# A change to a kernel

A Trainium2 kernel in Tile for eight cores. Each change is traced through the code before it is run; then its result is given, and at the end why.

## The inputs

From the reference program:

~~~python
D_MODEL = 1024
BATCH = 1
SEQ = 1024
DEPTH = 2
GRID_W = 64
CTX_LEN = 256
MIX_WIDTH = D_MODEL
N_MIXERS = 4
GROUP_WIDTH = MIX_WIDTH // N_MIXERS
HEAD_DIM = 64
RWKV_HEADS = GROUP_WIDTH // HEAD_DIM
DECAY_LORA = 64
ICLR_LORA = 64
GATE_LORA = 128
READ_COLS = GATE_LORA + GROUP_WIDTH
STATE_COLS = 2 * GROUP_WIDTH + 2 * DECAY_LORA + 2 * ICLR_LORA
RWKV_COLS = READ_COLS + STATE_COLS
POOL_WINDOWS = (2, 4, 8, 16)
POOL_GROUP_DIM = GROUP_WIDTH // len(POOL_WINDOWS)
FOURIER_GROUPS = 4
FOURIER_GROUP_DIM = GROUP_WIDTH // FOURIER_GROUPS
CONV_WIDTH = 31
N_IN = RWKV_COLS + GROUP_WIDTH + GROUP_WIDTH + 2 * GROUP_WIDTH
D_FF = -(-8 * D_MODEL // (3 * 256)) * 256
RMS_EPS = 1e-6
GN_EPS = 64e-5
LN_EPS = 1e-5
POS_BASE = 10000.0
kernel_name = 'hybrid_rwkv7_pool_fnet_conformer_dit'
~~~

The reference program's inputs, by name, type and shape, before any split over the cores:

~~~text
x: bfloat16 [1, 1024, 1024]
c: bfloat16 [1, 1024]
ctx: bfloat16 [1, 256, 1024]
c_ctx: bfloat16 [1024]
w_mod: bfloat16 [2, 1024, 6144]
b_mod: bfloat16 [2, 6144]
norm1_g: bfloat16 [2, 1024]
norm2_g: bfloat16 [2, 1024]
w_in: bfloat16 [2, 1024, 2176]
w_out: bfloat16 [2, 1024, 1024]
rwkv_mu_prev: bfloat16 [2, 1152]
rwkv_mu_next: bfloat16 [2, 1152]
rwkv_w0: bfloat16 [2, 2, 256]
rwkv_w2: bfloat16 [2, 2, 64, 256]
rwkv_a0: bfloat16 [2, 2, 256]
rwkv_a2: bfloat16 [2, 2, 64, 256]
rwkv_g2: bfloat16 [2, 128, 256]
rwkv_k_k: bfloat16 [2, 256]
rwkv_k_a: bfloat16 [2, 256]
rwkv_r_k: bfloat16 [2, 4, 64]
rwkv_gn_w: bfloat16 [2, 256]
rwkv_gn_b: bfloat16 [2, 256]
pool_w: bfloat16 [2, 4, 64, 64]
pool_scale: bfloat16 [2, 256]
fourier_w: bfloat16 [2, 256, 256]
conv_dw_w: bfloat16 [2, 31, 256]
conv_dw_b: bfloat16 [2, 256]
conv_ln_g: bfloat16 [2, 256]
conv_ln_b: bfloat16 [2, 256]
conv_pw: bfloat16 [2, 256, 256]
ffn_w_in: bfloat16 [2, 1024, 5632]
ffn_w_out: bfloat16 [2, 2816, 1024]
final_norm_g: bfloat16 [1024]
~~~

## The kernel

This version passes the check below. Parts that the changes do not touch are left out, as marked.

~~~python
import math
import numpy as np
import ml_dtypes
import concourse.bass as bass
import concourse.tile as tile
from concourse import mybir
BF = mybir.dt.bfloat16
F32 = mybir.dt.float32
I32 = mybir.dt.int32
A = mybir.AluOpType
AF = mybir.ActivationFunctionType
AX = mybir.AxisListType.X
PSUM = bass.MemoryType.PSUM
GROUP = [list(range(8))]
ALL = ("core_a", "core_b", "hbm")
HEAD = ("core_a", "core_b")
NPBF = ml_dtypes.bfloat16
CDEC = math.exp(-0.5) * 0.5
def input_shard_spec():
    return {
        "x": (None, ALL, None),
        "ctx": (None, ALL, None),
        "w_mod": (None, None, ALL),
        "rwkv_w2": (None, "hbm", None, HEAD),
        "rwkv_a2": (None, "hbm", None, HEAD),
        "rwkv_w0": (None, "hbm", HEAD),
        "rwkv_a0": (None, "hbm", HEAD),
        "rwkv_k_k": (None, HEAD),
        "rwkv_k_a": (None, HEAD),
        "rwkv_r_k": (None, HEAD, None),
    }
class Pack:
    def __init__(self, lead):
        self.lead, self.cols, self.n = lead, {}, 0
        self.parts = []
    def add(self, name, arr):
        arr = np.asarray(arr, dtype=np.float64)
        self.cols[name] = (self.n, arr.shape[-1])
        self.n += arr.shape[-1]
        self.parts.append(arr)
    def array(self, dt):
        return np.ascontiguousarray(np.concatenate(self.parts, axis=-1).astype(dt))
def make_consts():
    i = np.arange(128)
    eye = np.eye(128)
    cm = Pack(())
    cm.add("ident", eye)
    cm.add("o1024", np.full((128, 1), 1 / 1024))
    cm.add("o256", np.full((128, 1), 1 / 256))
    cm.add("bo64", np.stack([(i < 64) / 64, (i >= 64) / 64], 1))
    cm.first = cm.n
    cm.add("one", np.ones((128, 1)))
    cm.add("bd16", (i[:, None] // 16 == i[None] // 16))
    same64 = (i[:, None] // 64 == i[None] // 64)
    ang = 2 * np.pi * ((i[:, None] % 64) * (i[None] % 64) % 64) / 64
    cm.add("cd", np.where(same64, np.cos(ang), 0) / 8)
    cm.add("sd", np.where(same64, np.sin(ang), 0) / 8)
    cen = np.eye(64) - 1 / 64
    for hh in range(2):
        m = np.zeros((128, 128))
        m[0:64, 64 * hh:64 * hh + 64] = cen
        cm.add("cy%d" % hh, m)
    for hh in range(2):
        m = np.zeros((128, 128))
        m[64:128, 64 * hh:64 * hh + 64] = np.eye(64)
        cm.add("cb%d" % hh, m)
    for a, b in ((2, 2), (1, 2), (0, 1), (0, 2)):
        cm.add("d%d%d" % (a, b), np.diag(np.where(i < 64, a, b)))
    cm.add("lnc", eye - 1 / 256)
    cm.add("lno", -np.ones((128, 128)) / 256)
    cm.add("fold", np.eye(16)[i % 16])
    dp = Pack((2,))
    before = np.stack([i[:, None] < i[None], i[:, None] > i[None]])
    eq = np.stack([eye, eye]).astype(bool)
    after = before.transpose(0, 2, 1)
    blk = lambda n: (i[:, None] // n == i[None] // n)[None]
    dp.add("excl", before)
    dp.add("incl", before | eq)
    dp.add("rest", after)
    dp.add("m_rb", before | eq)
    dp.add("m_ak", before)
    dp.add("m_rk", before | eq)
    dp.add("pt", before & blk(16))
    dp.add("o32", before & blk(32) & ~blk(16))
    dp.add("o64", before & blk(64) & ~blk(32))
    dp.add("o128", before & ~blk(64))
    dp.add("p", after & blk(16))
    cp = Pack((8,))
    t = np.arange(1024)
    full = 2 * np.pi * (np.outer(t, t) % 1024) / 1024
    tc_ = np.arange(256)
    fullc = 2 * np.pi * (np.outer(tc_, tc_) % 256) / 256
    sl = lambda f, n: np.stack([f[:, n * s:n * s + n].reshape(8, n, n).transpose(1, 0, 2).reshape(n, 8 * n) for s in range(8)])
    cp.add("ctx", sl(np.cos(full) / 32, 128))
    cp.add("stx", sl(-np.sin(full) / 32, 128))
    slc = lambda f: np.stack([f[:, 32 * s:32 * s + 32].reshape(2, 128, 32).transpose(1, 0, 2).reshape(128, 64) for s in range(8)])
    cp.add("ctc", slc(np.cos(fullc) / 16))
    cp.add("stc", slc(-np.sin(fullc) / 16))
    fp = Pack((8,))
    omega = 1.0 / (10000.0 ** (np.arange(256, dtype=np.float32) / np.float32(256)))
    enc = lambda p: np.concatenate([np.sin(p[:, None] * omega), np.cos(p[:, None] * omega)], 1)
    er = enc(np.arange(16).astype(np.float32))
    fp.add("posr", np.stack([er[2 * s:2 * s + 2].T.reshape(4, 128, 2).transpose(1, 0, 2).reshape(128, 8) for s in range(8)]))
    inv = np.zeros((8, 128, 2, 192))
    for s in range(8):
        for j in range(2):
            for hf in range(2):
                hw = (1, 2, 4, 8)[2 * j + hf]
                for base, T, n, o in ((128 * s, 1024, 128, 0), (32 * s, 256, 32, 160)):
                    tt = base + np.arange(n)
                    c = (np.clip(tt + hw, 0, T) - np.clip(tt - hw, 0, T)) + (np.clip(tt + hw + 1, 0, T) - np.clip(tt - hw + 1, 0, T))
                    inv[s, 64 * hf:64 * hf + 64, j, o:o + n] = 1.0 / c
    ec = enc(np.arange(64).astype(np.float32))
    fp.add("posc", np.broadcast_to(ec.T.reshape(4, 128, 64).transpose(1, 0, 2).reshape(128, 256), (8, 128, 256)))
    fc = Pack((8,))
    fc.add("invc", inv.reshape(8, 128, 384))
    return cm, dp, cp, fp, fc
class Bank:
    def __init__(self, nc, t):
        self.nc, self.t, self.seen = nc, t, set()
    def mm(self, out, lhsT, rhs, key=0):
        first = key not in self.seen
        self.seen.add(key)
        if first:
            self.last = self.nc.tensor.matmul(out, lhsT, rhs, start=True, stop=True)
        else:
            self.last = self.nc.tensor.matmul(out, lhsT, rhs, start=False, stop=True, skip_group_check=True)
        return self.last
class Weights:
    def __init__(self, nc, pool, bufs):
        self.nc, self.pool, self.bufs = nc, pool, bufs
        self.units, self.tiles, self.issued, self.used = [], [], 0, 0
    def add(self, shape, loads):
        self.units.append((shape, loads))
    def issue(self, upto):
        while self.issued < min(upto, len(self.units)):
            shape, loads = self.units[self.issued]
            flat = self.pool.tile([128, 4096], BF, tag="w", bufs=self.bufs, name="w%d" % self.issued)
            n = int(np.prod(shape))
            v = flat[:, 0:n].rearrange("p (k n) -> p k n", k=shape[0])
            for dst, src in loads:
                self.nc.sync.dma_start(out=dst(v), in_=src)
            self.tiles.append(v)
            self.issued += 1
    def fill(self, hold=0, limit=10 ** 9):
        self.issue(min(self.used + self.bufs - hold, limit))
    def next(self):
        self.used += 1
        assert self.used <= self.issued
        return self.tiles[self.used - 1]
DBG = None
class Done(Exception):
    pass
def kernel(tc, ins, outs):
    nc = tc.nc
    with tc.tile_pool(name="sb", bufs=1) as sb, tc.tile_pool(name="ps", bufs=1, space=PSUM) as pp:
        try:
            body(tc, nc, ins, outs, sb, pp)
        except Done:
            pass
def body(tc, nc, ins, outs, sb, pp):
    V, S, T, P = nc.vector, nc.scalar, nc.tensor, nc.gpsimd
    cm, dp, cp, fp, fc = make_consts()
    def dbg(name, ap):
        if DBG != name:
            return
        n = ap.free_size() if hasattr(ap, "free_size") else int(np.prod(ap.shape[1:]))
        p = ap.shape[0]
        tmp = sb.tile([128, 4096], BF, tag="w", bufs=8, name="dbg")[:, 0:n]
        V.memset(tmp[:], 0.0)
        o = tmp[0:p, :]
        if len(ap.shape) == 3:
            o = o.rearrange("p (a b) -> p a b", a=ap.shape[1])
        if len(ap.shape) == 4:
            o = o.rearrange("p (a b c) -> p a b c", a=ap.shape[1], b=ap.shape[2])
        V.tensor_copy(o, ap)
        nc.sync.dma_start(out=outs[0][:, 0:n], in_=tmp[:])
        raise Done()
    def tl(shape, dt=BF, tag=None, bufs=1):
        return sb.tile(shape, dt, tag=tag, name=tag, bufs=bufs)
    cur = ["ps"]
    def bank(tag=None, dt=F32):
        tag = tag or cur[0]
        t = pp.tile([128, 512 if dt == F32 else 1024], dt, tag=tag, name=tag, bufs={"acc": 2, "mx": 2, "ps": 4}[tag])
        return Bank(nc, t)
    pid = nc.partition_id()
    dd = pid % 2
    hh = pid // 2
    warm = tl([128, 512], tag="rtmp")
    V.memset(warm[:], 0.0)
    wb = bank("mx")
    for _ in range(20):
        wb.mm(wb.t[:], warm[:, 0:128], warm[:])
    cmt = tl([128, cm.n], tag="cm")
    cmd = nc.inline_tensor(cm.array(NPBF), name="c_cm")
    nc.sync.dma_start(out=cmt[:, 0:cm.first], in_=cmd[:, 0:cm.first])
    ccr = tl([16, 128], tag="ccr")
    nc.sync.dma_start(out=ccr[0:8, :], in_=ins["c"][0].rearrange("(a b) -> a b", a=8))
    nc.sync.dma_start(out=ccr[8:16, :], in_=ins["c_ctx"].rearrange("(a b) -> a b", a=8))
    ws = Weights(nc, sb, 8)
    full = lambda v: v
    kp = lambda a: a.rearrange("(k p) n -> p k n", p=128)
    def add_mod(l):
        for u in range(2):
            ws.add((8, 384), [(full, kp(ins["w_mod"][l, :, 384 * u:384 * u + 384]))])
    def add_win(l):
        for o, n in ((128, 512), (640, 512), (0, 128), (1152, 512), (1664, 512)):
            ws.add((8, n), [(full, kp(ins["w_in"][l, :, o:o + n]))])
    def add_rest(l):
        for u in range(2):
            ws.add((8, 512), [(full, kp(ins["w_out"][l, :, 512 * u:512 * u + 512]))])
        for u in range(11):
            ws.add((8, 512), [
                ((lambda v: v[:, :, 0:256]), kp(ins["ffn_w_in"][l, :, 256 * u:256 * u + 256])),
                ((lambda v: v[:, :, 256:512]), kp(ins["ffn_w_in"][l, :, 2816 + 256 * u:2816 + 256 * u + 256]))])
        for u in range(6):
            n = min(4, 22 - 4 * u)
            ws.add((n, 1024), [(full, kp(ins["ffn_w_out"][l, 512 * u:512 * u + 128 * n, :]))])
    add_mod(0)
    add_win(0)
# ... lines 221 to 223 left out
    LIM = len(ws.units)
    add_rest(1)
    ws.issue(1)
    xin = tl([128, 1024], tag="ta")
    nc.sync.dma_start(out=xin[:], in_=ins["x"][0])
    cin = tl([32, 1024], tag="tta")
    nc.sync.dma_start(out=cin[:], in_=ins["ctx"][0])
    fpt = tl([128, fp.n], F32, tag="fp")
    nc.sync.dma_start(out=fpt[:], in_=nc.inline_tensor(fp.array(np.float32), name="c_fp")[bass.ds(pid, 1)].rearrange("o p n -> (o p) n"))
    ws.issue(2)
    vrow = tl([64, 2, 128], tag="hc")
    vrow2 = tl([22, 2, 128], tag="csq")
# ... lines 236 to 240 left out
    for name, n in (("b_mod", 48), ("norm1_g", 8), ("norm2_g", 8), ("rwkv_gn_w", 2), ("rwkv_gn_b", 2), ("pool_scale", 2),
                    ("conv_dw_b", 2), ("conv_ln_g", 2), ("conv_ln_b", 2)):
        vt = vrow[r:r + n, :, :] if r < 64 else vrow2[r - 64:r - 64 + n, :, :]
        vecs.append((vt, ins[name].rearrange("l (a b) -> a l b", a=n)))
        r += n
    vecs.append((vrow2[12:20, 0, :], ins["final_norm_g"].rearrange("(a b) -> a b", a=8)))
    for o, i in vecs[0:3]:
        nc.sync.dma_start(out=o, in_=i)
    smalls = []
    for w, name in enumerate(("rwkv_mu_prev", "rwkv_mu_next")):
# ... lines 251 to 255 left out
    def small_loads(n):
        for o, i in smalls[:n]:
            nc.sync.dma_start(out=o, in_=i)
        del smalls[:n]
    small_loads(6)
# ... lines 261 to 263 left out
    def late_loads(part):
        ds_ = lambda name, pack, dt, i: nc.inline_tensor(pack.array(dt), name=name)[bass.ds(i, 1)].rearrange("o p n -> (o p) n")
        if part == 0:
            nc.sync.dma_start(out=cmt[:, cm.first:], in_=cmd[:, cm.first:])
        elif part == 1:
            nc.sync.dma_start(out=dpt[:], in_=ds_("c_dp", dp, NPBF, dd))
        else:
            nc.sync.dma_start(out=fct[:], in_=ds_("c_fc", fc, np.float32, pid))
            nc.sync.dma_start(out=cpt[:], in_=ds_("c_cp", cp, NPBF, pid))
    scr = tl([1, 4], tag="scr")
    def fence(ap):
        return tc.issue_after(nc.sync.dma_start(out=scr[0:1, 0:2], in_=ap).ins)
    def pick(pack, t):
        def get(name):
            o, n = pack.cols[name]
            return t[:, o:o + n]
        return get
    CM, DP, CP, FP, FC = pick(cm, cmt), pick(dp, dpt), pick(cp, cpt), pick(fp, fpt), pick(fc, fct)
    ident = CM("ident")
    ccz = bank(dt=BF)
    T.transpose(ccz.t[:, 0:16], ccr[:], ident[0:16, 0:16])
    cth = tl([128, 16], F32, tag="cth")
# ... lines 286 to 290 left out
    h = tl([128, 8, 160], F32, tag="h")
    xp = bank(dt=BF)
    xpv = xp.t[:].rearrange("p (k t) -> p k t", k=8)
    for k in range(8):
        T.transpose(xpv[:, k, :], xin[:, 128 * k:128 * k + 128], ident)
    cpz = bank(dt=BF)
    cpv = cpz.t[:, 0:256].rearrange("p (k t) -> p k t", k=8)
    for k in range(8):
# ... lines 299 to 310 left out
    muq = muv[:, 0:72].rearrange("p (l n) -> p l n", l=4)
    vb = bank(dt=BF)
    for l in range(2):
        T.transpose(vb.t[:, 64 * l:64 * l + 64], vrow[:, l, :], ident[0:64, 0:64])
    V.tensor_copy(vec[:, :, 0:64], vb.t[:, 0:128].rearrange("p (l n) -> p l n", l=2))
    def vec_late():
        vb = bank("acc", dt=BF)
        for l in range(2):
            T.transpose(vb.t[:, 128 * l:128 * l + 22], vrow2[:, l, :], ident[0:22, 0:22])
        V.tensor_copy(vec[:, :, 64:86], vb.t[:, 0:256].rearrange("p (l n) -> p l n", l=2)[:, :, 0:22])
    modp, mdt = [], []
    mod_done = []
    def modulation(l, mw):
        mb = bank()
        for u in range(2):
            w = mw[u]
            for j in range(3):
# ... lines 328 to 330 left out
                yield
        ms = tl([128, 12], F32, tag="ms", bufs=2)
        V.tensor_copy(ms[:], mb.t[:, 0:12])
        if l == 0:
            with fence(ms[0:1, 0:1].bitcast(BF)):
                ws.issue(4)
                prep_dma(0)
                ws.issue(6)
                late_loads(0)
                small_loads(20)
        md = tl([128, 8, 12], F32, tag="md%d" % l)
        with tc.collective(replica_groups=GROUP, shared_outs=[md[:]], sems=1) as cc:
            (r1,) = cc.sems
            inc = cc.remote_dma_broadcast_einops(md[:], ms[:], remote_sem=r1, repeat="R p f -> S p R f")
            cc.wait_inc(r1, inc, acquire=[md[:]])
        mdt.append(md)
        mp = tl([128, 48, 2], F32, tag="mp%d" % l)
# ... lines 348 to 358 left out
    def shift_coefs():
        vb = bank("acc", dt=BF)
        T.transpose(vb.t[:, 0:74], murow[:], ident[0:74, 0:74])
        for l in range(2):
# ... lines 363 to 365 left out
        def musel(dst, lo, idx):
            src = muq[lo:lo + 64, :, bass.ds(idx, 1)] if not isinstance(idx, int) else muq[lo:lo + 64, :, idx:idx + 1]
            for l in range(2):
                V.tensor_copy(m3[lo:lo + 64, l, dst, 0:3:2].unsqueeze(2), src[:, l:4:2, :])
# ... lines 370 to 382 left out
    def newton(m, n, tag):
        y = tl([128, n], F32, tag=tag + "y", bufs=2)
        t = tl([128, n], F32, tag=tag + "t", bufs=2)
        V.tensor_scalar(t[:].bitcast(I32), m.bitcast(I32), 1, -1, A.logical_shift_right, A.bitwise_xor)
        mg = magic[:, 0:1].broadcast_to([128, n])
        V.tensor_tensor(y[:].bitcast(I32), t[:].bitcast(I32), mg, A.add)
        for _ in range(2):
            V.tensor_tensor(t[:], y[:], y[:], A.mult)
            V.scalar_tensor_tensor(t[:], t[:], -0.5, m, A.mult, A.mult)
            V.scalar_tensor_tensor(y[:], t[:], 1.5, y[:], A.add, A.mult)
        return y
    EPS = (1e-6, 64e-5)
# ... lines 395 to 397 left out
    def sqrt_next(ins):
        with tc.issue_after(ins):
            S.activation(epst[:, 2:3], epst[:, 0:1], AF.Sqrt)
    def busy(b, n, ins):
        if b is not None:
            with tc.issue_after(ins.ins):
                for _ in range(n):
                    T.matmul(b.t[:, 0:128], ident, ident, start=True, stop=True)
    def rstd(sqs, col, n, eps, tag="rs", idle=None):
        b = bank()
        for i, s in enumerate(sqs):
# ... lines 409 to 411 left out
            if i % 2:
                busy(idle, 3 if i < len(sqs) - 1 else 8, last_mm)
        tot = max(col(i)[2] for i in range(len(sqs))) + n
        m = tl([128, tot], F32, tag=tag + "m", bufs=2)
        if eps in EPS:
            S.activation(m[:], b.t[:, 0:tot], AF.Sqrt, bias=epst[:, EPS.index(eps):EPS.index(eps) + 1])
            y = tl([128, tot], F32, tag=tag + "y", bufs=2)
            V.reciprocal(y[:], m[:])
            return y
# ... lines 421 to 423 left out
    def spread(b, y, cols, ctx=True, stride=0):
        n = y.shape[1]
        hl = tl([128, 2, 8], tag="hl", bufs=2)
        V.tensor_copy(hl[:, 0, 0:n], y[:])
        hl_ins[0] = V.tensor_tensor(hl[:, 1, 0:n], y[:], hl[:, 0, 0:n], A.subtract).ins
        for cx, cc, o, half in cols:
            p, w = (slice(0, 128), 128) if not half else (slice(64 * half - 64, 64 * half), 64)
            for t in range(2):
                b.mm(b.t[p, o:o + 128], hl[:, t, cx:cx + 1].broadcast_to([128, w]), ident, key=half)
                if ctx:
                    b.mm(b.t[p, o + 128:o + 160], hl[:, t, cc:cc + 1].broadcast_to([128, w]), ident[:, 96:128], key=half)
        return b.last
    def norm(mod, l, which, nt, out):
# ... lines 437 to 444 left out
        for a in range(4):
            V.tensor_tensor(hn[:, 2 * a:2 * a + 2, 0:nt], h[:, 2 * a:2 * a + 2, 0:nt],
                            b.t[:, 0:nt].unsqueeze(1).broadcast_to([128, 2, nt]), A.mult)
            for k in (2 * a, 2 * a + 1):
                sh, sc = 8 * which + k, 8 * which + 8 + k
                if k % 2:
                    V.tensor_scalar(out[:, k, 0:128], hn[:, k, 0:128], mod[:, sc, 0:1], mod[:, sh, 0:1], A.mult, A.add)
                else:
                    S.activation(out[:, k, 0:128], hn[:, k, 0:128], AF.Identity, bias=mod[:, sh, 0:1], scale=mod[:, sc, 0:1])
                if nt > 128:
# ... lines 455 to 485 left out
    def prep_dma(l):
        q = nc.sync
        q.dma_start(out=bdl[0:64, 0:64], in_=ins["rwkv_w2"][l, 0])
        q.dma_start(out=bdl[64:65, 0:64], in_=ins["rwkv_w0"][l])
        q.dma_start(out=bdl[64:65, 64:128], in_=ins["rwkv_a0"][l])
        q.dma_start(out=a2r[64:128, :], in_=ins["rwkv_a2"][l, 0])
        q.dma_start(out=bc[:, 0, :], in_=ins["rwkv_k_a"][l:l + 1, :].broadcast_to([128, 64]))
        q.dma_start(out=bc[:, 1, :], in_=ins["rwkv_r_k"][l].broadcast_to([128, 64]))
        q.dma_start(out=wf[:], in_=kp(ins["fourier_w"][l]))
    def prep_dma2(l):
        q = nc.sync
        for g in range(2):
            o = 64 * g
            q.dma_start(out=bdp[o:o + 64, :, o:o + 64], in_=ins["pool_w"][l, g:4:2].rearrange("g c d -> c g d"))
        q.dma_start(out=pw[:], in_=kp(ins["conv_pw"][l]))
        q.dma_start(out=g2[:], in_=ins["rwkv_g2"][l])
    def prep_dve(l):
# ... lines 503 to 505 left out
        def diag(out, p, n, coef):
            w = n.stop - n.start
            V.tensor_tensor(out, ident[p, n].unsqueeze(1).broadcast_to([p.stop - p.start, 3, w]),
                            coef.unsqueeze(2).broadcast_to([p.stop - p.start, 3, w]), A.mult)
        m3k = tl([128, 3], F32, tag="m3k", bufs=2)
        V.tensor_scalar(m3k[hi, :], m3[hi, l, 0, :], muv[hi, 72 + l:73 + l], None, A.mult)
        diag(d0[lo, :, 0:64], lo, lo, m3[lo, l, 0, :])
# ... lines 513 to 520 left out
    def prep_cw(l, j):
        if True:
            ct = sb.tile([128, 4096], BF, tag="w", bufs=ws.bufs, name="cw")[:, 0:3968].rearrange("p (t c) -> p t c", t=31)
            cf = cvec[:, l, :].rearrange("p (t j) -> p t j", j=2)[:, :, j]
            for t0 in range(0, 31, 8):
                n = min(8, 31 - t0)
                P.tensor_tensor(ct[:, t0:t0 + n], ident.unsqueeze(1).broadcast_to([128, n, 128]),
                                cf[:, t0:t0 + n].unsqueeze(2).broadcast_to([128, n, 128]), A.mult)
        return ct
    def prep_four():
        for k in range(2):
            b = bank()
            b.mm(b.t[:, 0:256], CM("cd"), wf[:, k, :])
            b.mm(b.t[:, 256:512], CM("sd"), wf[:, k, :])
            S.activation(gfo[:, k, :], b.t[:], AF.Copy)
    sqrt_next(cth_i)
    for _ in modulation(0, [ws.next(), ws.next()]):
        pass
    mod0_last = mod_done[0]
    acc_rng = ((0, 3), (3, 6), (6, 8))
    SEG = ((1, 0, 2), (259, 2, 6), (259 + 512, 6, 10))
    tilecol = lambda i: 1 + 128 * i if i < 2 else 259 + 128 * (i - 2)
    for l in range(2):
        last = l == 1
        nt = 128 if last else 160
        mod = modp[l]
        hm = tl([128, 8, 160], tag="hm")
# ... lines 548 to 559 left out
        sbuf = tl([128, 8, 3, 160], tag="xt")
        sv = sbuf[:].rearrange("p (h d) b t -> p h d b t", d=2)
        P.memset(sbuf[64:128, :, 2, :], 0.0)
        w = ws.next()
        wv = w.rearrange("p k (two h c) -> p k h two c", two=2, h=4)
        for j in range(2):
# ... lines 566 to 571 left out
            V.tensor_copy(sv[:, 2 * j:2 * j + 2, 1, 0, :], sv[:, 2 * j:2 * j + 2, 0, 0, :])
        w = ws.next()
        wv = w[:, :, 256:512].rearrange("p k (two d c) -> p k d two c", two=2, d=2)
        b = bank()
# ... lines 576 to 582 left out
        for j in range(2):
# ... lines 584 to 588 left out
            V.tensor_copy(sv[0:64, 2 * j:2 * j + 2, 1, 2, :], sv[0:64, 2 * j:2 * j + 2, 0, 2, :])
        with tc.collective(replica_groups=GROUP, shared_outs=[seq[:]], sems=1) as cc:
            (r1,) = cc.sems
            i1 = cc.remote_dma_broadcast_einops(seq[:, :, 259:1283].rearrange("p b (r t) -> p b r t", r=8), sbuf[:, :, :, 0:128],
                                                remote_sem=r1, rearrange="R p S b t -> S p b R t")
            i2 = cc.remote_dma_broadcast_einops(seq[:, :, 1:257].rearrange("p b (r t) -> p b r t", r=8), sbuf[:, :, :, 128:160],
                                                remote_sem=r1, rearrange="R p S b t -> S p b R t")
            cw.append(prep_cw(l, 1))
            cc.wait_inc(r1, i1 + i2, acquire=[seq[:]])
        if l == 0:
            with fence(seq[0:1, 0, 259:261]):
                late_loads(1)
                ws.issue(7)
                late_loads(2)
                prep_dma2(0)
        def uput(j, psum):
            S.activation(uh[:, j, 16:144], psum[:, 0:128], AF.Copy)
            if not last:
                V.tensor_copy(uh[:, j, 176:208], psum[:, 128:160])
        cur[0] = "mx"
        w = ws.next()
        b = bank()
        for k in range(8):
            b.mm(b.t[:, 0:nt], w[:, k, :], hm[:, k, 0:nt])
        uput(0, b.t)
        w = ws.next()
        uf = tl([128, 2, 160], tag="uf")
        for m in range(4):
# ... lines 617 to 619 left out
            if m < 2:
                uput(1 + m, b.t)
            else:
                S.activation(uf[:, m - 2, 0:nt], b.t[:, 0:nt], AF.Copy)
        cur[0] = "ps"
        def columns2():
            if l == 0:
                prep_four()
            w = ws.next()
            for j in range(2):
                ba, bb = bank("acc"), bank("acc")
# ... lines 631 to 652 left out
            pqa = sb.tile([128, 4096], BF, tag="w", bufs=ws.bufs, name="pqa")[:].rearrange("p (r f) -> p r f", r=8)
            with tc.collective(replica_groups=GROUP, shared_outs=[edo[:], pqa], sems=1) as cc:
                (r1,) = cc.sems
                i1 = cc.remote_dma_broadcast_einops(edo[:, 1:9, 0:64 * (5 if last else 6)], ed[:, 0:5 if last else 6, :].rearrange("p j t -> p (j t)"),
                                                    remote_sem=r1, repeat="R p f -> S p R f")
                i1 = i1 + cc.remote_dma_broadcast_einops(pqa, pq[:], remote_sem=r1, repeat="R p f -> S p R f")
                cc.wait_inc(r1, i1, acquire=[edo[:], pqa])
            lf = edo[:, bass.ds(pid, 1), 0:320].rearrange("p o (j s e t) -> p (o j) s e t", j=5, s=2, e=2)
            rt = edo[:, bass.ds(pid + 2, 1), 0:320].rearrange("p o (j s e t) -> p (o j) s e t", j=5, s=2, e=2)
            for s, (o, n) in enumerate(((0, 128), (160, 32))):
                P.tensor_copy(uh[:, :, o:o + 16], lf[:, :, s, 1, :])
# ... lines 664 to 666 left out
        if last:
            pqa, pool_after = columns2()
        nx = 128 if last else 192
        segs = ((0, 0, 128),) if last else ((0, 0, 128), (160, 128, 32))
        bview = lambda b: b.t[:, 0:320].rearrange("p (j t) -> p j t", j=2)[:, :, 0:nt]
        for c, i0, i1 in SEG:
# ... lines 673 to 678 left out
        for i in range(0, 10, 2):
# ... lines 680 to 687 left out
            if i in (2, 6):
                S.activation(rkv[:, i:i + 2].rearrange("p s a c -> p (s a c)"), b.t[:], AF.Copy)
            else:
                V.tensor_copy(rkv[:, i:i + 2].rearrange("p s a c -> p (s a c)"), b.t[:])
        rr, kraw, kk, vv = (rkv[:, :, a, :] for a in range(4))
# ... lines 693 to 758 left out
        with fence(pqa[0:1, 0, 0:2]):
            ws.fill(hold=3)
        ycat = tl([128, 8, 160], tag="ycat")
        with tc.issue_after(pool_after):
# ... lines 763 to 771 left out
        def acc_of(m):
            a = next(a for a, (x, z) in enumerate(acc_rng) if x <= m < z)
            return accs[a], accs[a].t[:, 160 * (m - acc_rng[a][0]):160 * (m - acc_rng[a][0]) + nt]
        def wout(ks, m):
            a, o = acc_of(m)
            for k in ks:
                a.mm(o, wo[m // 4][:, k, 128 * (m % 4):128 * (m % 4) + 128], ycat[:, k, 0:nt])
            return a.last
        def mixers():
# ... lines 781 to 827 left out
            for j in range(2):
                for k in range(2):
                    b.mm(b.t[:, 160 * j:160 * j + nt], CM("lnc") if j == k else CM("lno"), hc[:, k, 0:nt])
            csq = tl([128, 2, 160], tag="csq")
            if last:
# ... lines 833 to 884 left out
            dbg("ycat%d" % l, ycat[:, 2:8, 0:nt])
            ws.fill()
        mw = [ws.next(), ws.next()] if l == 0 else None
        def late():
            wo.extend([ws.next(), ws.next()])
            accs.extend([bank("acc"), bank("acc"), bank("mx")])
            for m in range(8):
                wout(range(2, 8), m)
                yield
        filler = mixers()
        def step(n=1):
            for _ in range(n):
                cur[0] = "mx"
                next(filler, None)
                cur[0] = "ps"
        ft = tl([128, 5, 4, 128], tag="seq")
        for p0 in range(0, 5, 2):
            n = min(2, 5 - p0)
            b = bank(dt=BF)
            for p in range(n):
                for a in range(4):
                    T.transpose(b.t[:, 512 * p + 128 * a:512 * p + 128 * a + 128],
                                tm[:, a, 2 * (p0 + p):2 * (p0 + p) + 2, :].rearrange("p i c -> p (i c)"), ident)
            (S.activation if p0 != 2 else V.tensor_copy)(ft[:, p0:p0 + n].rearrange("p a k t -> p (a k t)"), b.t[:, 0:512 * n],
                                                        *((AF.Copy,) if p0 != 2 else ()))
        rx = tl([128, 10, 4, 128], tag="rm")
        rm = rx[:, :, 1:4, :]
# ... lines 912 to 941 left out
        GR = ((0, 4), (4, 8), (8, 10))
        tags = ["ps", "ps", "acc"]
        cnt = [0]
        def item(tag, mms, add=None):
            o = tl([128, 10, 128], tag=tag)
            for gi, (i0, i1) in enumerate(GR):
                b = bank(tags[cnt[0] % len(tags)])
                cnt[0] += 1
                for i in range(i0, i1):
                    for lt, rh in mms(i) + ([(ident, add[:, i])] if add is not None and gi != 1 else []):
                        b.mm(b.t[:, 128 * (i - i0):128 * (i - i0) + 128], lt, rh)
                src = b.t[:, 0:128 * (i1 - i0)].rearrange("p (i t) -> p i t", t=128)
                if gi != 1:
                    S.activation(o[:, i0:i1], src, AF.Copy)
                elif add is None:
                    V.tensor_copy(o[:, i0:i1], src)
                else:
                    V.tensor_tensor(o[:, i0:i1], src, add[:, i0:i1], A.add)
            return o
        def small(rhs, add, lhs):
            o = tl([128, 10, 16], tag="tc", bufs=2)
            b = bank(tags[cnt[0] % len(tags)])
            cnt[0] += 1
            for i in range(10):
                b.mm(b.t[:, 16 * i:16 * i + 16], lhs(i), rhs(i))
            V.tensor_tensor(o[:], b.t[:, 0:160].rearrange("p (i c) -> p i c", c=16), add, A.add)
            return o
# ... lines 969 to 990 left out
        for i0, i1 in GR:
            n = i1 - i0
            tml = V.tensor_tensor(Tm[:, i0:i1].rearrange("p i (b c) -> p i b c", c=16), tcm[:, i0:i1].unsqueeze(2).broadcast_to([128, n, 8, 16]),
                            CM("bd16").rearrange("p (b c) -> p b c", c=16).unsqueeze(1).broadcast_to([128, n, 8, 16]), A.mult)
            tm_last = tml
        Tt = item("tta", lambda i: [(Tm[:, i], ident)])
        step()
        for lev in range(2):
            w1 = item("pb", lambda i: [(xt[:, i, 1 + lev], Tm[:, i])])
            step()
            g = "ba"[lev % 2]
            T2 = item("t" + g, lambda i: [(Tt[:, i], w1[:, i])], add=Tm) if lev == 0 else None
            step()
            Tt = item("tt" + g, lambda i: [(w1[:, i], Tt[:, i])], add=Tt)
            step()
            Tm = T2
        dbg("tt%d" % l, Tt[:])
        step(100)
        tags = ["ps"]
        filler = late()
        av = tl([128, 10, 64], tag="av")
        for i0, i1 in ((0, 8), (8, 10)):
            b = bank()
            for i in range(i0, i1):
                b.mm(b.t[:, 64 * (i - i0):64 * (i - i0) + 64], rm[:, i, 1, :], vv[:, i, :])
            S.activation(av[:, i0:i1], b.t[:, 0:64 * (i1 - i0)].rearrange("p (i c) -> p i c", c=64), AF.Copy)
        z1 = tl([128, 10, 128], tag="qb")
        for i0, i1 in GR:
            b = bank()
            for i in range(i0, i1):
                o = 128 * (i - i0)
                b.mm(b.t[:, o:o + 64], Tt[:, i], tm[:, 0, i, :])
                b.mm(b.t[:, o + 64:o + 128], Tt[:, i], av[:, i, :])
            zs = b.t[:, 0:128 * (i1 - i0)].rearrange("p (i t) -> p i t", t=128)
            if i0 == 4:
                V.tensor_copy(z1[:, i0:i1], zs)
            else:
                S.activation(z1[:, i0:i1], zs, AF.Copy)
        y1 = item("pb", lambda i: [(xt[:, i, 3], z1[:, i])])
        zz = item("qa", lambda i: [(Tt[:, i], y1[:, i])], add=z1)
        dbg("zz%d" % l, zz[:])
        with tc.issue_after(tm_last.ins):
            V.tensor_reduce(coef[:], pr[:], AX, A.add)
            V.tensor_tensor(bon[:], vv, coef[:].unsqueeze(2).broadcast_to([128, 10, 64]), A.mult)
        for i0, i1 in ((0, 8), (8, 10)):
            b = bank()
            for i in range(i0, i1):
                b.mm(b.t[0:64, 64 * (i - i0):64 * (i - i0) + 64], zz[:, i, 0:64], be[:, i, :])
            V.tensor_tensor(mt[0:64, i0:i1, :], b.t[0:64, 0:64 * (i1 - i0)].rearrange("p (i c) -> p i c", c=64), dpc[:, i0:i1, :], A.add)
            b = bank()
            for i in range(i0, i1):
                o = b.t[0:64, 64 * (i - i0):64 * (i - i0) + 64]
                b.mm(o, be[:, i, :], zz[:, i, 64:128])
                b.mm(o, ke[:, i, :], vv[:, i, :])
            S.activation(bs[0:64, i0:i1], b.t[0:64, 0:64 * (i1 - i0)].rearrange("p (i c) -> p i c", c=64), AF.Copy)
        mtf, bsf, ssf = (a[:].rearrange("p i c -> p (i c)") for a in (mt, bs, sst))
        def slot(i):
            j = 1 - i if i < 2 else 11 - i
            return i + dd * (j - i)
        b1, b2 = bank(), bank()
        reg = lambda i: (b1 if i < 5 else b2, (b1 if i < 5 else b2).t[0:64, 64 * (i % 5):64 * (i % 5) + 64])
        for i in range(9):
            bb, o = reg(i)
            bb.mm(o, ident[:, 0:64], bsf[:, bass.ds(slot(i) * 64, 64)])
            if i:
                bb.mm(o, mtf[:, bass.ds(slot(i) * 64, 64)], sst[:, i, :])
            V.tensor_copy(sst[0:64, i + 1, :], o)
            if i > 2:
                step()
        dbg("sst%d" % l, sst[:])
        y0 = 2 if last else 0
        for i0, i1 in GR:
            b = bank()
            for i in range(max(i0, y0), i1):
                o = b.t[0:64, 128 * (i - i0):128 * (i - i0) + 128]
                b.mm(o, zz[:, i, 0:64], rm[:, i, 0, :])
                s = i % 2
                b.mm(o, ident[:, 64 * s:64 * s + 64], ft[:, i // 2, 1, :])
            ii = max(i0, y0)
            S.activation(rpt[0:64, ii:i1], b.t[0:64, 128 * (ii - i0):128 * (i1 - i0)].rearrange("p (i t) -> p i t", t=128), AF.Copy)
        ysb = tl([128, 1280], tag="pa")
        for i0, i1 in GR:
            b = bank()
            ii = max(i0, y0)
            for i in range(ii, i1):
                c = slice(128 * (i - i0), 128 * (i - i0) + 128)
                o = b.t[0:64, c]
                b.mm(o, vv[:, i, :], rm[:, i, 2, :], key=0)
                b.mm(o, zz[:, i, 64:128], rm[:, i, 0, :], key=0)
                b.mm(o, ssf[:, bass.ds(slot(i) * 64, 64)], rpt[:, i, :], key=0)
                b.mm(b.t[64:128, c], bon[:, i, :], ident, key=1)
            if i0 == 4:
                ysb_i = S.activation(ysb[:, 128 * ii:128 * i1], b.t[:, 128 * (ii - i0):128 * (i1 - i0)], AF.Copy).ins
            else:
                V.tensor_copy(ysb[:, 128 * ii:128 * i1], b.t[:, 128 * (ii - i0):128 * (i1 - i0)])
        dbg("ysb%d" % l, ysb[:])
        ret = tl([128, 8, 160], tag="pb")
        with tc.collective(replica_groups=GROUP, shared_outs=[ret[:]], sems=1) as cc:
            (r1,) = cc.sems
            i1 = cc.remote_dma_broadcast_einops(ret[:, :, 0:128], ysb[:, 256:1280].rearrange("p (s t) -> p s t", s=8),
                                                remote_sem=r1, rearrange="R p S t -> S p R t")
            if not last:
                i1 = i1 + cc.remote_dma_broadcast_einops(ret[:, :, 128:160], ysb[:, 0:256].rearrange("p (s t) -> p s t", s=8),
                                                         remote_sem=r1, rearrange="R p S t -> S p R t")
            cc.wait_inc(r1, i1, acquire=[ret[:]])
        pool_after = nc.cur_bb.bb.instructions[-1]
        step(100)
        sqrt_next(ysb_i)
        idle = bank("mx")
        cb, bb = bank(), bank()
        for j in range(2):
            for hd in range(2):
                for d in range(2):
                    cb.mm(cb.t[:, 160 * j:160 * j + nt], CM("cy%d" % hd), ret[:, 4 * j + 2 * hd + d, 0:nt])
                    bb.mm(bb.t[:, 160 * j:160 * j + nt], CM("cb%d" % hd), ret[:, 4 * j + 2 * hd + d, 0:nt])
        gsq = tl([128, 2, 160], tag="csq")
        if last:
            V.memset(gsq[:, :, 128:160], 0.0)
        S.activation(gsq[:, :, 0:nt], bview(cb), AF.Square)
        y = rstd([gsq[:, j, :] for j in range(2)], lambda i: (CM("bo64"), 2 * i, 4 + 2 * i), 2, 64e-5, tag="rg", idle=idle)
        cen = tl([128, 2, 160], F32, tag="cen")
        bon2 = tl([128, 2, 160], F32, tag="bon2")
        for j in range(2):
            S.activation(bon2[:, j, 0:nt], bb.t[:, 160 * j:160 * j + nt], AF.Identity, bias=vec[:, l, 66 + j:67 + j])
            V.scalar_tensor_tensor(cen[:, j, 0:nt], cb.t[:, 160 * j:160 * j + nt], vec[:, l, 64 + j:65 + j], gate[:, j, 0:nt], A.mult, A.mult)
        rb = bank()
        busy(idle, 8, spread(rb, y, [(2 * j + z, 4 + 2 * j + z, 160 * j, z + 1) for j in range(2) for z in range(2)], ctx=not last))
        with tc.issue_after(hl_ins[0]):
            V.tensor_tensor(bon2[:, :, 0:nt], bon2[:, :, 0:nt], gate[:, :, 0:nt], A.mult)
        V.tensor_tensor(cen[:, :, 0:nt], cen[:, :, 0:nt], bview(rb), A.mult)
        V.tensor_tensor(ycat[:, 0:2, 0:nt], cen[:, :, 0:nt], bon2[:, :, 0:nt], A.add)
        dbg("yr%d" % l, ycat[:, 0:2, 0:nt])
        for m in range(8):
            wo_last = wout(range(2), m)
        ws.fill()
        def residual(g):
            for a, (x, z) in enumerate(acc_rng):
                for m in range(x, z):
                    _, o = acc_of(m)
                    V.scalar_tensor_tensor(h[:, m, 0:128], o[:, 0:128], mod[:, 8 * g + m, 0:1], h[:, m, 0:128], A.mult, A.add)
                if not last:
                    tmp = tl([128, 3, 32], F32, tag="rtmp", bufs=1)
                    src = accs[a].t[:, 0:160 * (z - x)].rearrange("p (m t) -> p m t", t=160)[:, :, 128:160]
                    V.tensor_tensor(tmp[:, 0:z - x, :], src, mod[:, 8 * g + x:8 * g + z, 1:2].broadcast_to([128, z - x, 32]), A.mult)
                    V.tensor_tensor(h[:, x:z, 128:160], h[:, x:z, 128:160], tmp[:, 0:z - x, :], A.add)
        residual(2)
        if not last:
            with tc.issue_after(wo_last.ins):
                for _ in modulation(1, mw):
                    pass
        dbg("hm_%d" % l, h[:])
        hm = tl([128, 8, 160], tag="hm")
        norm(mod, l, 3, nt, hm)
        act = tl([128, 22, 160], tag="rm")
        for u in range(11):
            w = ws.next()
            bg, bu = bank(), bank()
            for s in range(2):
                for k in range(8):
                    bg.mm(bg.t[:, 160 * s:160 * s + nt], w[:, k, 128 * s:128 * s + 128], hm[:, k, 0:nt])
            for s in range(2):
                for k in range(8):
                    bu.mm(bu.t[:, 160 * s:160 * s + nt], w[:, k, 256 + 128 * s:256 + 128 * s + 128], hm[:, k, 0:nt])
            tg = tl([128, 2, 160], tag="tg", bufs=2)
            tg_i = S.activation(tg[:, :, 0:nt], bview(bg), AF.Tanh, scale=0.5).ins
            sgu = tl([128, 2, 160], tag="sgu", bufs=2)
            V.scalar_tensor_tensor(sgu[:, :, 0:nt], tg[:, :, 0:nt], 1.0, bview(bg), A.add, A.mult)
            di = V.tensor_tensor(act[:, 2 * u:2 * u + 2, 0:nt], sgu[:, :, 0:nt], bview(bu), A.mult)
            if u == 4 and not last:
                with fence(act[0:1, 0, 0:2]):
                    prep_dma(l + 1)
                    prep_dma2(l + 1)
            if u == 8 and not last:
                with tc.issue_after(di.ins):
                    prep_dve(l + 1)
            ws.fill(limit=LIM if not last else 10 ** 9)
        sqrt_next(tg_i)
        if not last:
            prep_four()
        accs = [bank("acc"), bank("acc"), bank("mx")]
        for u in range(6):
            w = ws.next()
            for k in range(w.shape[1]):
                for m in range(8):
                    a, o = acc_of(m)
                    a.mm(o, w[:, k, 128 * m:128 * m + 128], act[:, 4 * u + k, 0:nt])
            ws.fill(limit=LIM if not last else 10 ** 9)
        residual(5)
        dbg("h_%d" % l, h[:])
    sq = tl([128, 8, 160], tag="qa")
    S.activation(sq[:], h[:], AF.Square)
    y = rstd([sq[:, k, :] for k in range(8)], lambda i: (CM("o1024"), 0, 1), 1, 1e-6)
    hg = tl([128, 8, 128], tag="ta")
    for k in range(8):
        V.tensor_scalar(hg[:, k, :], h[:, k, 0:128], vec[:, 0, 76 + k:77 + k], None, A.mult)
    b = bank(dt=BF)
    for k in range(8):
        T.transpose(b.t[:, 128 * k:128 * k + 128], hg[:, k, :], ident)
    fo = tl([128, 1024], tag="tta")
    V.tensor_scalar(fo[:], b.t[:], y[:, 0:1], None, A.mult)
    fa = [sb.tile([128, 4096], BF, tag="w", bufs=ws.bufs, name="fa%d" % i)[:].rearrange("p (r f) -> p r f", r=8) for i in range(2)]
    with tc.collective(replica_groups=GROUP, shared_outs=fa, sems=1) as cc:
        (r1,) = cc.sems
        inc = 0
        for i in range(2):
            inc = inc + cc.remote_dma_broadcast_einops(fa[i], fo[:, 512 * i:512 * i + 512], remote_sem=r1, repeat="R p f -> S p R f")
        cc.wait_inc(r1, inc, acquire=fa)
    for i in range(2):
        nc.sync.dma_start(out=outs[0][0, :, 512 * i:512 * i + 512].rearrange("(r p) f -> p r f", p=128), in_=fa[i])
~~~

## The check

Each version is built for the chip and then run in the instruction-level simulator with its race detector on. The run must end, and the outputs must be finite and agree with the reference within bounds. A version can fail by a data race, a semaphore race, a deadlock, NaN or inf, wrong values, a read of memory that it has not written, or a refusal by the build. The simulator fills memory that was never written with NaN and refuses most reads of bytes that still belong to an earlier tile. Tile gives a tile its slot at its first write; tiles of one tag take their slots in the order in which the code first writes them, while other ready work may be reordered; a deadlock over slots is found when the kernel is built. The race detector takes semaphore waits and drains, with what follows from them, as order. Queue order serves between TensorE's matmuls and transposes, except in the row-tile case below; on another engine it does not order a compute instruction's write after an earlier compute instruction's read, whatever the distance. It also counts as data races, when nothing orders them, two engines on one PSUM bank and 32-partition quadrant, reads included; two matmuls from different row tiles of one tiling mode into one bank and quadrant; and two Pool instructions in which different Q7 cores both read or both write the same 16 partitions, the cores being counted from each operand's start partition. A wait on an engine's compute instruction covers its earlier compute instructions. Most reads of SBUF or PSUM bytes last written under another tensor's name are refused, padding included.

## Change 1, to the kernel above

~~~diff
--- before.py
+++ after.py
@@ -4,6 +4,7 @@
 import concourse.bass as bass
 import concourse.tile as tile
 from concourse import mybir
+from concourse.replica_groups import get_cc_xor_peer_info
 BF = mybir.dt.bfloat16
 F32 = mybir.dt.float32
 I32 = mybir.dt.int32
@@ -1188,12 +1189,20 @@
         T.transpose(b.t[:, 128 * k:128 * k + 128], hg[:, k, :], ident)
     fo = tl([128, 1024], tag="tta")
     V.tensor_scalar(fo[:], b.t[:], y[:, 0:1], None, A.mult)
-    fa = [sb.tile([128, 4096], BF, tag="w", bufs=ws.bufs, name="fa%d" % i)[:].rearrange("p (r f) -> p r f", r=8) for i in range(2)]
+    fa = [sb.tile([128, 4096], BF, tag="w", bufs=ws.bufs, name="fa%d" % i)[:].rearrange("p (r f) -> p r f", r=4) for i in range(2)]
     with tc.collective(replica_groups=GROUP, shared_outs=fa, sems=1) as cc:
         (r1,) = cc.sems
-        inc = 0
-        for i in range(2):
-            inc = inc + cc.remote_dma_broadcast_einops(fa[i], fo[:, 512 * i:512 * i + 512], remote_sem=r1, repeat="R p f -> S p R f")
-        cc.wait_inc(r1, inc, acquire=fa)
-    for i in range(2):
-        nc.sync.dma_start(out=outs[0][0, :, 512 * i:512 * i + 512].rearrange("(r p) f -> p r f", p=128), in_=fa[i])
+        for arm in tc.SwitchCoreId([mybir.EngineType.Pool], n=128):
+            me = arm.logical % 8
+            first = arm.logical - me
+            if me:
+                to = get_cc_xor_peer_info(arm.logical, me, node_id_4=arm.node_id_4)
+                cc.remote_dma(fa[me // 4][:, me % 4, :], fo[:], remote_sem=r1, pid=to.peer_pid, routing_id=to.peer_routing_id,
+                              dma_engine_mask=to.peer_dma_mask)
+            else:
+                total = sum(bin(get_cc_xor_peer_info(first + r, r, node_id_4=arm.node_id_4).peer_dma_mask).count("1") for r in range(1, 8))
+                cc.wait_entry_barrier(synchronizes=[])
+                cc.wait_inc(r1, total, acquire=fa)
+    nc.scalar.dma_start(out=outs[0][0, 0:128, :], in_=fo[:])
+    nc.sync.dma_start(out=outs[0][0, 128:512, :].rearrange("(r p) f -> p r f", p=128), in_=fa[0][:, 1:4])
+    nc.sync.dma_start(out=outs[0][0, 512:1024, :].rearrange("(r p) f -> p r f", p=128), in_=fa[1])
~~~

### Trace

1. The diff, hunk by hunk.
 - The import adds `get_cc_xor_peer_info`, a host-side helper. No memory is touched.
 - `fa`: two tiles of tag "w", `[128, 4096]` BF, now viewed as `r=4`, so `[128, 4, 1024]` each instead of `[128, 8, 512]`.
 - The two broadcasts and the wait that every core ran are removed. In their place is a switch on the core id on Pool, with 128 arms. An arm with `me != 0` sends `fo` once. An arm with `me == 0` runs the entry barrier and a wait on `r1` for `total`.
 - The two output DMAs become three: `fo` to rows 0..127 on the scalar queue, `fa[0][:, 1:4]` to rows 128..511, and `fa[1]` to rows 512..1023 on the sync queue.

2. Space and slots. Each `fa` tile is still 4096 × 2 = 8192 bytes per partition in tag "w" with `bufs=ws.bufs` = 8. Two tiles were taken before and two are taken now, after the last `ws.next()` of layer 1. The old holders of those slots are tiles last read by matmuls or DMAs of layer 1. Nothing grows, so no space or slot question remains.

3. Shapes of the send. For `me=1` the destination is `fa[0][:, 1, :]`, `[128, 1024]`. For `me=3` it is `fa[0][:, 3, :]`, for `me=4` it is `fa[1][:, 0, :]`, and for `me=7` it is `fa[1][:, 3, :]`. The source `fo[:]` is `[128, 1024]` BF. Both sides have 128 partitions in dim 0 and 1024 contiguous elements, with no cast. The row `fa[0][:, 0, :]` has no writer on any core, and no output line reads it, because the read starts at 1.

4. Target of the send. The peer is the XOR of `arm.logical` with `me`. For logical 5, `me=5`, and 5 xor 5 = 0. For logical 13, `me=5`, and 13 xor 5 = 8 = `first`. Every sender therefore targets the core with rank 0 of its group. Seven sends arrive there, into seven disjoint regions, and none arrives on ranks 1 to 7.

5. The count on rank 0. `total` sums the mask bit counts for r = 1..7, computed as the peer info of `first + r` with XOR r, which is the same call that each sender makes for its own mask. Seven terms match seven senders. Could the wait be met early by part of the increments? The Trainium skill's page on DMA engines says that each participating engine posts its increment only after its data has landed, and that only the full count means everything landed. The wait is for the sum over all of them, so partial arrival does not meet it. How many engines a given mask really uses lies with the builder, but both sides use the same mask.

6. Readiness of rank 0. A sender must not write `fa` while rank 0 still reads old weights from those slots. The rank-0 arm calls `cc.wait_entry_barrier(synchronizes=[])` because it sends nothing, and `shared_outs=fa` is still declared on the collective. The sender's own barrier handling is inside `remote_dma`, as it was inside the broadcast helper. No printed line shows it being skipped. Nothing here establishes a race.

7. Output DMAs on rank 0. `outs[0][0, 0:128, :]` is `[128, 1024]`, like `fo`. Rows 128..511 are 3 × 128, giving a `[128, 3, 1024]` view that matches `fa[0][:, 1:4]`. Rows 512..1023 are 4 × 128, matching `fa[1]`. Rank r lands at rows 128r: r=1 at 128, r=3 at 384, r=4 at 512, r=7 at 896. The three DRAM regions are disjoint, so different queues do no harm. `fo` is written by VectorE and then read by the DMAs, a dependency that Tile tracks. The read of `fa` follows the acquire in the arm. Rank 0 produces the right result.

8. The same lines on rank 3. Its arm has `me=3`: it sends `fo` to rank 0 and runs no `wait_inc`. The removed block held two things for rank 3: the local arrival of eight blocks of `fo`, its own included, and the wait for them. Neither is replaced. The three output DMAs stand outside the switch, at the indentation of `with`, so rank 3 executes them too.

9. Who writes `fa` on rank 3 before `fa[0][:, 1:4]` is read? Candidate writers are:
 - the `remote_dma` of some other rank, but by step 4 all go to rank 0;
 - its own `remote_dma`, whose destination is the peer's copy, not the local one;
 - a memset, of which there is none on `fa`;
 - the acquire, which orders accesses and moves no bytes, and which this arm does not run in any case.
 The slots were earlier filled under tag "w" by weight loads such as `w%d`, or by `cw` or `pqa`. The bytes under `fa[0]` and `fa[1]` on rank 3 were therefore last written under another tile's name.

10. Does anything guard the read? The DMAs carry no condition on `pid`, and Tile's static dependency only makes them follow the switch block. Rank 3 reaches `nc.sync.dma_start(... in_=fa[0][:, 1:4])` once Pool leaves its arm. This read, of bytes last written under another name, is refused. Ranks 1 to 7 are all in this position, whatever the schedule. Should only rank 0's output be compared, the read on the other ranks still takes place.

11. Values, if the read were let through. On rank 3 rows 0..127 would receive rank 3's `fo` instead of rank 0's, and the rest would be old weights. That comparison would come after the read, so it ranks second.

12. Weighing. Rank 0 is consistent in shapes, count and placement. The certain fault is on ranks 1 to 7, where the unconditional output DMAs read `fa` tiles that nothing ever writes on those cores. It is met at the first of the two `fa` output DMAs there, before any comparison. A pass would need the check to ignore those cores' reads. The forecast is a refused read of another tile's bytes.

Verdict before the run: it reads memory that it has not written, or goes out of bounds (chance of passing: 27 in 100).

### Result

The version read memory that it had not written, or went out of bounds.

~~~text
concourse.bass_interp.WorkerFailure: Worker process crashed during simulation: 2 (exit code 1), 3 (exit code 1), 5 (exit code 1), 6 (exit code 1), 8 (exit code 1)
Worker 2 raised RuntimeError: Attempt to read data for sbuf tensor fa0_5097 (id: 348) accessed memory that's potentially conflicting with
- w44_4497 (line 139, id: 317)
(The other workers' errors are in this exception's `raised`, and on stderr.)
~~~

## Why change 1 failed

Another version passed the same check. Against the failing version:

~~~diff
--- before.py
+++ after.py
@@ -1192,7 +1192,7 @@
     fa = [sb.tile([128, 4096], BF, tag="w", bufs=ws.bufs, name="fa%d" % i)[:].rearrange("p (r f) -> p r f", r=4) for i in range(2)]
     with tc.collective(replica_groups=GROUP, shared_outs=fa, sems=1) as cc:
         (r1,) = cc.sems
-        for arm in tc.SwitchCoreId([mybir.EngineType.Pool], n=128):
+        for arm in tc.SwitchCoreId([mybir.EngineType.Pool, mybir.EngineType.SP], n=128):
             me = arm.logical % 8
             first = arm.logical - me
             if me:
@@ -1203,6 +1203,6 @@
                 total = sum(bin(get_cc_xor_peer_info(first + r, r, node_id_4=arm.node_id_4).peer_dma_mask).count("1") for r in range(1, 8))
                 cc.wait_entry_barrier(synchronizes=[])
                 cc.wait_inc(r1, total, acquire=fa)
-    nc.scalar.dma_start(out=outs[0][0, 0:128, :], in_=fo[:])
-    nc.sync.dma_start(out=outs[0][0, 128:512, :].rearrange("(r p) f -> p r f", p=128), in_=fa[0][:, 1:4])
-    nc.sync.dma_start(out=outs[0][0, 512:1024, :].rearrange("(r p) f -> p r f", p=128), in_=fa[1])
+                nc.sync.dma_start(out=outs[0][0, 0:128, :], in_=fo[:])
+                nc.sync.dma_start(out=outs[0][0, 128:512, :].rearrange("(r p) f -> p r f", p=128), in_=fa[0][:, 1:4])
+                nc.sync.dma_start(out=outs[0][0, 512:1024, :].rearrange("(r p) f -> p r f", p=128), in_=fa[1])
~~~

The three output DMAs stand after the switch, so all eight cores run them. The new sends fill `fa` on one core per group only: for each `me` from 1 to 7 the peer is `arm.logical` xor `me`, which is `first`. On the other seven cores nothing writes `fa[0]` or `fa[1]`.

The deciding rule comes from the statement of the check: most reads of SBUF or PSUM bytes last written under another tensor's name are refused. Worker 2 read `fa0` and met `w44`. The two share tag "w" with 8 slots. If the units number 52, as the printed `add_` functions suggest (2 + 5 + 19 per layer, some calls left out), `fa0` follows `w51` and takes the slot of `w44`, 52 - 8 = 44. The message does not name the instruction, but the only line that reads `fa[0]` is the sync DMA with `in_=fa[0][:, 1:4]`.

A wait would not help: a reader after the join already waits for the largest count announced in any arm. The join pads the other arms up to that count, which brings no data.

The repair moves the three DMAs into the `me == 0` arm and adds `mybir.EngineType.SP` to the switch, whose queue issues them. That is a cure, since the stale reads are gone. On a chip the seven cores would copy old weights to `outs[0]`. Whether that harms depends on whether those outputs are shared or used, which is not printed.

The trace in hindsight. The forecast was right, and steps 8 to 10 reached the cause, with step 9 deciding by listing the possible writers of `fa` on rank 3.

Step 8 is false in "Neither is replaced": the arrival is gone, but reads after the join still wait for the largest arm's count, padded on the other cores. Step 10 is false for the same reason in "only makes them follow the switch block". Neither changes the outcome.

Step 5 leaves the masks to the builder; the same send and `total` stand in the passing version, which settles that doubt in the simulator, as it does the barrier doubt of step 6. The second fault, step 11, is absent from the passing version, where only the `me == 0` arm writes output. A comparison of the failing values was not run.

To carry over. When a broadcast to all cores becomes a send to one, list every later reader of the receive buffer and check that it runs only on the core that receives. A wait padded at a join orders the read but supplies no bytes.
